# Two-layer transformer with biased and differential attention and gated feed-forward blocks

A Trainium2 kernel in raw Bass, and a series of changes to it. Each change is traced through the code, then its result is given.

Five engine programs run in one block and are ordered only by semaphores; `ttr_done`, `y_done`, `lo_done`, `d_lo`, `qk_done`, `op_done`, `d_done`, `y_out0` and `y_out1` start at 1, so most waits on them carry `1 +`. For each head and query tile, `qk` on the Tensor engine writes scores into `S_BANK[m]`, `ttr` on Vector adds `BIAS` and writes `E0` or `E1` with its row minimum, and `exp` on ACT exponentiates in place. `turn` transposes the normalised tile into `T_BANK`, `hi` and `lo` split it into `AT`, and `pv` accumulates against `VS` in `PV_BANK`. ACT stores the results to `y_dram`, from which `out_projection` reloads them through `YL` and adds into `X`. `ffn` streams gate, up and down weights, with `DR` as the single buffer for the down tiles.

## The inputs

The reference program's inputs, by name, type and shape:

~~~text
x: float32 [1, 1024, 1024]
a0_norm: float32 [1024]
a0_w_in: float32 [1024, 3072]
a0_w_out: float32 [1024, 1024]
a0_rpb: float32 [8, 15, 31]
f0_norm: float32 [1024]
f0_w_gate: float32 [1024, 2816]
f0_w_up: float32 [1024, 2816]
f0_w_down: float32 [2816, 1024]
a1_norm: float32 [1024]
a1_w_qkv: float32 [1024, 3072]
a1_w_out: float32 [1024, 1024]
a1_lam_q1: float32 [64]
a1_lam_k1: float32 [64]
a1_lam_q2: float32 [64]
a1_lam_k2: float32 [64]
a1_subln: float32 [128]
f1_norm: float32 [1024]
f1_w_gate: float32 [1024, 2816]
f1_w_up: float32 [1024, 2816]
f1_w_down: float32 [2816, 1024]
final_norm: float32 [1024]
~~~

## The kernel

This version passes the check below. Parts that the changes do not touch are left out, as marked.

~~~python
import math
import numpy as np
import concourse.bass as bass
from concourse import mybir
D = 1024
T = 1024
KC = D // 128
DH = 64
F = 2816
FT = F // 128
NP = 8
NQ = T // 128
RMS_EPS = 1e-6
SUBLN_EPS = 1e-5
LAM_INIT = 0.8 - 0.6 * math.exp(-0.3)
GRID, ROWS, COLS = 64, 8, 16
BIG = 1e30
BIAS_W = T + (NQ - 1) * 128
EDGE_ROWS, MID_ROWS = 14, 10
TAB_B = (EDGE_ROWS + MID_ROWS) * GRID
PROJ = 3 * NP
W_ATTN = [0, PROJ + KC + 2 * FT]
W_OUT = [w + PROJ for w in W_ATTN]
W_FFN = [w + KC for w in W_OUT]
N_STRIPS = 2 * (PROJ + KC + 2 * FT)
def key_tiles(kind, n):
    if kind != "B":
        return 0, NQ
    lo = max(0, min(2 * n - ROWS // 2, 2 * NQ - ROWS))
    hi = max(0, min(2 * n + 1 - ROWS // 2, 2 * NQ - ROWS)) + ROWS
    return lo // 2, (hi + 1) // 2 - lo // 2
def bias_start(kind, n):
    if kind != "B":
        return 128 * (NQ - 1 - n)
    first = 2 * key_tiles("B", n)[0] - 2 * n
    if key_tiles("B", n)[1] == 5:
        return (EDGE_ROWS + first + 4) * GRID
    return (first + 6) * GRID
def build(nc, x_in, wstrips, wdown, gains, subln, lams, ali_a, ali_c, tab_b, out):
    f32, f32r = mybir.dt.float32, mybir.dt.float32r
    ALU, ACT = mybir.AluOpType, mybir.ActivationFunctionType
    place = [-(-nc.sbuf_base // 64) * 64]
    def sb(name, shape, dt=f32):
        size = int(np.prod(shape[1:])) * 4
        t = nc.alloc_sbuf_tensor_at(name, shape, dt, offset=place[0])
        place[0] += -(-size // 32) * 32
        return t
    HH = sb("HH", [128, KC, T], f32r)
    HL = sb("HL", [128, KC, T], f32r)
    RSTD = sb("RSTD", [128, T])
    WS = sb("WS", [128, 2, 2, 1024], f32r)
    WR = sb("WR", [128, 2, 512])
    IDENT = sb("IDENT", [128, 128])
    ONES = sb("ONES", [128, 128])
    GAIN = sb("GAIN", [128, 5, KC])
    SUBG = sb("SUBG", [128, 2])
    NEGLAM = sb("NEGLAM", [128, 4])
    EPS = sb("EPS", [128, 2])
    ST = sb("ST", [128, 2, 8])
    region = place[0]
    XY = sb("XY", [128, 4, 128], f32r)
    KS = sb("KS", [128, 2, 2, T], f32r)
    QR = sb("QR", [128, 2, T])
    VS = sb("VS", [128, 2, NQ, 256], f32r)
    BIAS = sb("BIAS", [128, 2, 2, BIAS_W])
    AT = sb("AT", [128, 2, NQ, 2, 256], f32r)
    E0 = sb("E0", [128, T])
    E1 = sb("E1", [128, 2, T])
    YS = sb("YS", [128, 2, 256])
    assert place[0] <= nc.sbuf_usable_end
    place[0] = region
    X = sb("X", [128, KC, T])
    SQ = sb("SQ", [128, 2, T])
    ACC = sb("ACC", [128, T])
    shared = place[0]
    LV = sb("LV", [128, 4, DH])
    LP = sb("LP", [128, 2, DH])
    place[0] = shared
    YL = sb("YL", [128, 2, T])
    YH = sb("YH", [128, KC, T], f32r)
    YO = sb("YO", [128, KC, T], f32r)
    assert place[0] <= nc.sbuf_usable_end
    place[0] = shared
    DR = sb("DR", [128, 1024])
    DS = sb("DS", [128, 2, 1024], f32r)
    SIL = sb("SIL", [128, T])
    UT = sb("UT", [128, T])
    PROD = sb("PROD", [128, T])
    AH = sb("AH", [128, T], f32r)
    AL = sb("AL", [128, T], f32r)
    y_dram = nc.dram_tensor("y_scratch", [KC, 128, T], f32, kind="Internal").ap()
    x_dram = nc.dram_tensor("x_scratch", [128, KC, T], f32, kind="Internal").ap()
    PS = nc.alloc_psum_tensor("PS", [128, 8, 512], f32)
    S_BANK, T_BANK, PV_BANK, FILL_BANK = (0, 2), 4, 6, 7
    G_BANK, U_BANK, D_BANK, SSQ_BANK = 0, 2, 4, 4
    def banks(a, n, w=512):
        return PS[:, a:a + n, 0:w].rearrange("p a b -> p (a b)")
    def f(ap):
        return ap.bitcast(f32)
    S = {}
    for name in ("ones_ready ident_ready gains_full consts_ready lam_ready acc_zero "
# ... lines 102 to 104 left out
                 "fill_done fill_evac kmul_done khi_done tv_done vhi_done vlo_done "
                 "xy_act xy_dve bias_full0 bias_full1 bneg_done qk_done ttr_done exp_done rec_done "
                 "p0_ready p1_ready c1_ready escaled t_done hi_done lo_done pv_done y_copy y_done "
                 "y_out0 y_out1 yl_full0 yl_full1 yhi_done ylo_done ysq_done yssq_done ysqrt_done yrec_done ynorm_done "
                 "dve_passed pool_passed op_done op_free g_done u_done gmul_done sil_done umul_done prod_done ahi_done alo_done "
                 "d_full d_hi d_lo d_done d_free xy_zero out_ready out_full").split():
        S[name] = nc.alloc_semaphore(name)
    def unit(P, n, m, kind):
        return 8 * P + 2 * (n // 2) + m if kind != "C" else 64 + 4 * (P - 8) + n // 2
    def t_count(P, n, m, kind):
        return 16 * P + 2 * n + m + 1 if kind != "C" else 128 + 8 * (P - 8) + n + 1
    def iterations(eng, body, head, layer):
# ... lines 117 to 131 left out
    FILLS = [(0, 0, 24), (1, 0, 24), (2, 0, 24), (3, 0, 12), (3, 12, 24), (4, 0, 24), (5, 0, 12), (5, 12, 24)]
    EVAC_AT = {1: 0, 2: 1, 3: 2, 5: 3, 6: 4}
    TV_AT = {2: 0, 4: 1}
    SPLIT_AT = {0: 4, 3: 5, 6: 6}
    def w_base(P):
        return 3 * P if not isinstance(P, int) or P < 8 else W_ATTN[1] + 3 * (P - 8)
    def strip_of(P, layer):
        return 3 * P if layer == 0 else 3 * P + (W_ATTN[1] - 24)
    def sync_program(e):
        def raw(w):
            for x in range(2):
                if not (isinstance(w, int) and w == 0):
                    e.wait_ge(S["w_lo"], 2 * w + x - 1)
                e.dma_start(WR[:, x, :], wstrips[w, x]).then_inc(S[f"raw_full{x}"], 16)
        def load_x(src):
            for c in range(4):
                e.dma_start(X[:, 2 * c:2 * c + 2, :], src[:, 2 * c:2 * c + 2, :]).then_inc(S[f"x_full{c}"], 16)
        def bias(P, par, kind):
            e.wait_ge(S["ttr_done"], 1 + 16 * (P - 1) if not isinstance(P, int) or P else 1)
            if kind == "C":
                e.dma_start(BIAS[:, par, 0, :], ali_c[P - 8]).then_inc(S[f"bias_full{par}"], 16)
            else:
                src, w = (ali_a, BIAS_W) if kind == "A" else (tab_b, TAB_B)
                pair = P if kind == "A" else P - 4
                e.dma_start(BIAS[:, par, :, 0:w], src[pair]).then_inc(S[f"bias_full{par}"], 16)
        def attention(layer):
            P0 = 8 * layer
            kind = "AC"[layer]
            w0 = strip_of(P0, layer)
            raw(w0 + 2)
            e.wait_ge(S["rstd_done"], 2 * layer + 1)
            bias(P0, 0, kind)
            raw(w0 + 3)
            raw(w0 + 4)
            def body(P, par, kind, nxt, looks):
                if nxt is None:
                    return
                w = strip_of(P, layer)
                raw(w + 5)
                if nxt != "AB":
                    bias(P + 1, 1 - par, nxt)
                raw(w + 6)
                raw(w + 7)
            if layer == 0:
                with e.Fori(0, 2) as i:
                    for par in range(2):
                        P = 2 * i + par
                        w = strip_of(P, layer)
                        raw(w + 5)
                        e.wait_ge(S["ttr_done"], 1 + 16 * P)
                        e.dma_start(BIAS[:, 1 - par, :, :], ali_a[P + 1]).then_inc(S[f"bias_full{1 - par}"], 16)
                        raw(w + 6)
                        raw(w + 7)
                for P in range(4, 8):
                    body(P, P % 2, "B", "B" if P < 7 else None, True)
            else:
                iterations(e, body, lambda *a: None, 1)
        def out_projection(o):
            last = 8 * o + 7
            kind = "BC"[o]
            e.wait_ge(S["y_out0"], 1 + 16 * (32 if o == 0 else 48))
            e.wait_ge(S["y_out1"], 1 + 16 * (32 if o == 0 else 48))
            for k in range(KC):
                if k >= 2:
                    e.wait_ge(S["ylo_done"], 8 * o + k - 1)
                e.dma_start(YL[:, k % 2, :], y_dram[k]).then_inc(S[f"yl_full{k % 2}"], 16)
                if k == 1:
                    load_x(x_in if o == 0 else x_dram)
            with e.Fori(0, KC // 2) as i:
                for b in range(2):
                    raw(W_OUT[o] + 2 * i + b + 2)
        def ffn(n):
            e.wait_ge(S["op_done"], 1 + 16 * (n + 1))
            def body(t, last=False):
                w = W_FFN[n] + 2 * t
                e.wait_ge(S["d_lo"], 1 + FT * n + t)
                e.dma_start(DR[:, :], wdown[FT * n + t]).then_inc(S["d_full"], 16)
                if not last:
                    raw(w + 2)
                    raw(w + 3)
            with e.Fori(0, FT - 1) as t:
                body(t)
            body(FT - 1, last=n == 1)
        e.dma_start(GAIN[:, :, :], gains).then_inc(S["gains_full"], 16)
        e.dma_start(LV[:, :, :], lams.partition_broadcast(128)).then_inc(S["gains_full"], 16)
        e.dma_start(SUBG[:, 0:1], subln).then_inc(S["gains_full"], 16)
        for c in range(2):
            e.dma_start(X[:, 2 * c:2 * c + 2, :], x_in[:, 2 * c:2 * c + 2, :]).then_inc(S[f"x_full{c}"], 16)
        for x in range(2):
            e.dma_start(WR[:, x, :], wstrips[0, x]).then_inc(S[f"raw_full{x}"], 16)
        for c in range(2, 4):
            e.dma_start(X[:, 2 * c:2 * c + 2, :], x_in[:, 2 * c:2 * c + 2, :]).then_inc(S[f"x_full{c}"], 16)
        raw(1)
        attention(0)
        out_projection(0)
        ffn(0)
        e.wait_ge(S["d_free"], 4 + 16 * FT)
        e.dma_start(x_dram, X[:, :, :]).then_inc(S["x_saved"], 16)
        e.wait_ge(S["x_saved"], 16)
# ... lines 231 to 251 left out
        def head(P, par, kind):
            norm1(P, 0, kind)
        def body(P, par, kind, nxt, looks):
            for n in range(NQ):
                if n < NQ - 1:
                    norm1(P, n + 1, kind)
                elif looks:
                    norm1(P + 1, 0, kind)
        iterations(e, body, head, 0)
    def act_program(e):
        def w_split(w, slot, used=None):
            if used:
                e.wait_ge(S[used[0]], used[1])
            for x in range(2):
                e.wait_ge(S[f"raw_full{x}"], 16 * w + 16)
                e.activation(WS[:, slot, 0, 512 * x:512 * x + 512], WR[:, x, :], ACT.Copy).then_inc(S["w_hi"], 1)
        def prep_chunk(N, j, b):
            if not (isinstance(j, int) and 8 * N + j < 1):
                e.wait_ge(S["sadd"], 8 * N + j - 1)
            e.activation(SQ[:, b, :], X[:, j, :], ACT.Square).then_inc(S["sq_done"], 1)
            if N < 4:
                e.activation(HH[:, j, :], X[:, j, :], ACT.Copy, scale=GAIN[:, N, bass.ds(j, 1)]).then_inc(S["xhi_done"], 1)
        def root(N):
            e.wait_ge(S["ssq_done"], N + 1)
            e.activation(RSTD[:, :], banks(SSQ_BANK, 2), ACT.Sqrt, scale=1.0 / D, bias=EPS[:, 0:1]).then_inc(S["sqrt_done"], 1)
        def xy(P, par, n):
            e.wait_ge(S["fill_evac"], 6 * P + (5 if n < 4 else 6))
            e.wait_ge(S["qk_done"], 1 + 16 * P + 2 * n)
            q = QR[:, par, 128 * n:128 * n + 128]
            e.activation(XY[0:64, 0, :], q[0:64], ACT.Copy).then_inc(S["xy_act"], 1)
            e.activation(XY[64:128, 1, :], q[64:128], ACT.Copy).then_inc(S["xy_act"], 1)
        def exp(P, n, m, kind):
            k0, nk = key_tiles(kind, n)
            e.wait_ge(S["ttr_done"], 1 + 16 * P + 2 * n + m + 1)
            t = (E0[:, 0:128 * nk] if m == 0 else E1[:, n % 2, 0:128 * nk])
            e.activation(t, t, ACT.Exp, scale=-1.0, bias=ST[:, n % 2, m:m + 1],
                         accum_out=ST[:, n % 2, 2 + m:3 + m]).then_inc(S["exp_done"], 1)
        def escale(P, n):
            e.wait_ge(S["c1_ready"], 8 * P + n + 1 - 64)
            e.activation(E1[:, n % 2, :], E1[:, n % 2, :], ACT.Copy, scale=ST[:, n % 2, 6:7]).then_inc(S["escaled"], 1)
        def khi(P, par, kk):
            e.wait_ge(S["kmul_done"], 2 * P + kk + 1)
            c = 512 * kk
            e.activation(KS[0:64, par, 0, c:c + 512], PS[0:64, FILL_BANK, :], ACT.Copy).then_inc(S["khi_done"], 1)
            e.activation(KS[64:128, par, 1, c:c + 512], PS[64:128, FILL_BANK, :], ACT.Copy).then_inc(S["khi_done"], 1)
        def vhi(P, par, vv, kind):
            e.wait_ge(S["tv_done"], 2 * P + vv + 1)
            if kind == "C":
                dst = VS[:, par, 4 * vv:4 * vv + 4, 0:128]
                src = PS[:, PV_BANK, :].rearrange("p (k d) -> p k d", k=4)
            else:
                dst = VS[:, par, 4 * vv:4 * vv + 4, :].rearrange("p k (m s d) -> p k m s d", m=2, s=2)[:, :, :, 0, :]
                src = PS[:, PV_BANK, :].rearrange("p (k m d) -> p k m d", k=4, m=2)
            e.activation(dst, src, ACT.Copy).then_inc(S["vhi_done"], 1)
        def hi(P, n, m, kind):
            k0, nk = key_tiles(kind, n)
            b = m if kind != "C" else (n // 2) % 2
            e.wait_ge(S["t_done"], t_count(P, n, m, kind))
            e.wait_ge(S["pv_done"], unit(P, n, m, kind) + 1)
            c = 128 * (n % 2)
            e.activation(AT[:, b, k0:k0 + nk, 0, c:c + 128],
                         banks(T_BANK, 2)[:, 0:128 * nk].rearrange("p (k q) -> p k q", k=nk),
                         ACT.Copy).then_inc(S["hi_done"], 1)
        def y_copy(P, n, m, kind):
            u = unit(P, n, m, kind)
            e.wait_ge(S["pv_done"], u + 3)
            e.wait_ge(S[f"y_out{m}"], 1 + 64 * P + 16 * (n // 2))
            e.activation(YS[0:64, m, :], PS[64:128, PV_BANK, 0:256], ACT.Copy).then_inc(S["y_copy"], 1)
        def y_dma(P, n, m, kind):
            e.wait_ge(S["y_done"], 1 + unit(P, n, m, kind) + 1)
            c = 256 * (n // 2)
            if kind == "C":
                b = (n // 2) % 2
                e.dma_start(y_dram[P - 8, :, c:c + 256], YS[:, b, :]).then_inc(S[f"y_out{b}"], 16)
            else:
                e.dma_start(y_dram[P, 64 * m:64 * m + 64, c:c + 256], YS[0:64, m, :]).then_inc(S[f"y_out{m}"], 16)
        def attention(layer):
            P0, kind = 8 * layer, "AC"[layer]
            w0 = strip_of(P0, layer)
            w_split(w0 + 1, 1, ("u_done", FT * layer) if layer else None)
            w_split(w0 + 2, 0, ("fill_done", 6 * P0 + 2))
            vhi(P0, 0, 0, kind)
            khi(P0, 0, 0)
            vhi(P0, 0, 1, kind)
            khi(P0, 0, 1)
            w_split(w0 + 3, 1, ("fill_done", 6 * P0 + 4))
            def start(P, par, kind):
# ... lines 339 to 344 left out
            def body(P, par, kind, nxt, looks):
                w = strip_of(P, layer)
                for n in range(NQ):
                    after = n + 1 if n < NQ - 1 else 8
                    go = n < NQ - 1 or looks
                    Pn, nn, parn = (P, n + 1, par) if n < NQ - 1 else (P + 1, 0, 1 - par)
                    if nxt and EVAC_AT.get(n) in (2, 3):
                        khi(P + 1, 1 - par, EVAC_AT[n] - 2)
                    hi(P, n, 0, kind)
                    if go:
                        exp(Pn, nn, 0, kind)
                    if n < NQ - 2:
                        xy(P, par, n + 2)
                    elif looks:
                        xy(P + 1, 1 - par, n - 6)
                    if kind != "C":
                        hi(P, n, 1, kind)
                    if go:
                        exp(Pn, nn, 1, kind)
                        if kind == "C":
                            escale(Pn, nn)
                    if nxt and n in TV_AT:
                        vhi(P + 1, 1 - par, TV_AT[n], kind)
                    if n % 2 and kind != "C":
                        y_copy(P, n, 0, kind)
                    if nxt and n in SPLIT_AT:
                        w_split(w + SPLIT_AT[n], (par + SPLIT_AT[n]) % 2, ("fill_done", 6 * P + {0: 6, 3: 8, 6: 10}[n]))
                    if n % 2:
                        if kind != "C":
                            y_copy(P, n, 1, kind)
                            y_dma(P, n, 0, kind)
                        y_dma(P, n, 1 if kind != "C" else 0, kind)
            iterations(e, body, start, layer)
        def out_projection(o):
            for k in range(KC):
                b = k % 2
                e.wait_ge(S[f"yl_full{b}"], 16 * (4 * o + k // 2 + 1))
                if o == 0:
                    e.activation(YH[:, k, :], YL[:, b, :], ACT.Copy).then_inc(S["yhi_done"], 1)
                else:
                    if k >= 2:
                        e.wait_ge(S["ynorm_done"], k - 1)
                    e.activation(SQ[:, b, :], YL[:, b, :], ACT.Square).then_inc(S["ysq_done"], 1)
                    e.wait_ge(S["yssq_done"], k + 1)
                    e.activation(SQ[:, b, :], banks(SSQ_BANK, 2), ACT.Sqrt, scale=1.0 / 128,
                                 bias=EPS[:, 1:2]).then_inc(S["ysqrt_done"], 1)
                    e.wait_ge(S["ynorm_done"], k + 1)
                    e.activation(YH[:, k, :], YL[:, b, :], ACT.Copy).then_inc(S["yhi_done"], 1)
            N = 2 * o + 1
            e.wait_ge(S["fill_done"], 48 * (o + 1))
            with e.Fori(0, KC // 2) as i:
                for b in range(2):
                    j = 2 * i + b
                    w_split(W_OUT[o] + j + 1, (b + 1) % 2, ("op_done", 1 + 16 * o + 2 * j))
                    e.wait_ge(S["op_free"], 16 * o + 2 * j + 2 + 4)
                    prep_chunk(N, j, b)
            root(N)
        def ffn(n):
            def body(t, first=False, last=False, final=False):
                TT = FT * n + t
                if not first:
                    e.wait_ge(S["d_full"], 16 * TT)
                    e.wait_ge(S["d_done"], 1 + 16 * (TT - 1))
                    e.activation(DS[:, 0, :], DR[:, :], ACT.Copy).then_inc(S["d_hi"], 1)
                    e.wait_ge(S["prod_done"], TT)
                    e.activation(AH[:, :], PROD[:, :], ACT.Copy).then_inc(S["ahi_done"], 1)
                if not last:
                    w_split(W_FFN[n] + 2 * t + 1, 1, ("op_done", 1 + 16 * (n + 1)) if first else ("u_done", TT))
                    e.wait_ge(S["gmul_done"], TT + 1)
                    e.activation(SIL[:, :], banks(G_BANK, 2), ACT.Silu).then_inc(S["sil_done"], 1)
                    if not final:
                        w_split(W_FFN[n] + 2 * t + 2, 0, ("g_done", TT + 1))
            body(0, first=True)
            with e.Fori(1, FT - 1) as t:
                body(t)
            body(FT - 1, final=n == 1)
            body(FT, last=True)
            N = 2 * n + 2
            for j in range(KC):
                e.wait_ge(S["d_free"], 4 + 16 * (FT * (n + 1) - 1) + 2 * j + 2)
                prep_chunk(N, j, j % 2)
            root(N)
        w_split(0, 0)
        for name in ("y_out0", "y_out1"):
            e.sem_inc(S[name], 1)
        e.wait_ge(S["lam_ready"], 2)
# ... lines 431 to 443 left out
    def dve_program(e):
        def w_split(w, slot):
            for x in range(2):
                e.wait_ge(S["w_hi"], 2 * w + x + 1)
                c = 512 * x
                e.tensor_tensor(WS[:, slot, 1, c:c + 512], WR[:, x, :], f(WS[:, slot, 0, c:c + 512]),
                                ALU.subtract).then_inc(S["w_lo"], 1)
# ... lines 451 to 454 left out
        def prep_chunk(N, j, b):
            e.wait_ge(S["sq_done"], 8 * N + j + 1)
            e.wait_ge(S["acc_zero"], N + 1)
            if not (isinstance(j, int) and 8 * N + j == 0):
                e.wait_ge(S["sadd"], 8 * N + j)
            e.tensor_tensor(ACC[:, :], ACC[:, :], SQ[:, b, :], ALU.add).then_inc(S["sadd"], 1)
            if N < 4:
                e.wait_ge(S["xhi_done"], 8 * N + j + 1)
                e.scalar_tensor_tensor(out=HL[:, j, :], in0=X[:, j, :], scalar=GAIN[:, N, bass.ds(j, 1)],
                                       in1=f(HH[:, j, :]), op0=ALU.mult, op1=ALU.subtract).then_inc(S["xlo_done"], 1)
# ... lines 465 to 491 left out
                src = PS[:, PV_BANK, :].rearrange("p (k d) -> p k d", k=4)
            else:
                v = VS[:, par, 4 * vv:4 * vv + 4, :].rearrange("p k (m s d) -> p k m s d", m=2, s=2)
                dst, high = v[:, :, :, 1, :], v[:, :, :, 0, :]
                src = PS[:, PV_BANK, :].rearrange("p (k m d) -> p k m d", k=4, m=2)
            e.tensor_tensor(dst, src, f(high), ALU.subtract).then_inc(S["vlo_done"], 1)
        def xy(P, par, n):
            e.wait_ge(S["fill_evac"], 6 * P + (5 if n < 4 else 6))
            e.wait_ge(S["qk_done"], 1 + 16 * P + 2 * n)
            q = QR[:, par, 128 * n:128 * n + 128]
            e.tensor_copy(XY[64:128, 0, :], q[0:64])
            e.tensor_copy(XY[0:64, 1, :], q[64:128])
            e.wait_ge(S["xy_act"], 16 * P + 2 * n + 2)
            e.tensor_tensor(XY[0:64, 2, :], q[0:64], f(XY[0:64, 0, :]), ALU.subtract)
            e.tensor_tensor(XY[64:128, 3, :], q[64:128], f(XY[64:128, 1, :]), ALU.subtract).then_inc(S["xy_dve"], 1)
        def ttr(P, par, n, m, kind):
            k0, nk = key_tiles(kind, n)
            e.wait_ge(S["qk_done"], 1 + 16 * P + 2 * n + m + 1)
            c = bias_start(kind, n)
            t = (E0[:, 0:128 * nk] if m == 0 else E1[:, n % 2, 0:128 * nk])
            e.sem_inc(S["dve_passed"], 1)
            e.tensor_tensor_reduce(out=t, in0=banks(S_BANK[m], 2)[:, 0:128 * nk],
                                   in1=BIAS[:, par, m if kind != "C" else 0, c:c + 128 * nk],
                                   scale=1.0, scalar=3e38, op0=ALU.add, op1=ALU.min,
                                   accum_out=ST[:, n % 2, m:m + 1]).then_inc(S["ttr_done"], 1)
        def recip(P, n, m):
            e.wait_ge(S["exp_done"], 16 * P + 2 * n + m + 1)
            e.reciprocal(ST[:, n % 2, 4 + m:5 + m], ST[:, n % 2, 2 + m:3 + m]).then_inc(S["rec_done"], 1)
        def norm0(P, n, kind):
            k0, nk = key_tiles(kind, n)
            e.wait_ge(S["rec_done"], 16 * P + 2 * n + 1)
            e.tensor_scalar(E0[:, 0:128 * nk], E0[:, 0:128 * nk], ST[:, n % 2, 4:5], None,
                            ALU.mult).then_inc(S["p0_ready"], 1)
        def factors(P, n):
            e.wait_ge(S["exp_done"], 16 * P + 2 * n + 2)
            e.reciprocal(ST[:, n % 2, 4:6], ST[:, n % 2, 2:4]).then_inc(S["rec_done"], 1)
            e.wait_ge(S["rec_done"], 128 + 8 * P + n + 1 - 64)
            e.tensor_tensor(ST[:, n % 2, 6:7], ST[:, n % 2, 5:6], NEGLAM[:, 2:3], ALU.mult).then_inc(S["c1_ready"], 1)
        def combine(P, n):
            e.wait_ge(S["escaled"], 8 * P + n + 1 - 64)
            e.scalar_tensor_tensor(out=E0[:, :], in0=E0[:, :], scalar=ST[:, n % 2, 4:5], in1=E1[:, n % 2, :],
                                   op0=ALU.mult, op1=ALU.add).then_inc(S["p0_ready"], 1)
        def lo(P, n, m, kind):
            k0, nk = key_tiles(kind, n)
            b = m if kind != "C" else (n // 2) % 2
            e.wait_ge(S["hi_done"], t_count(P, n, m, kind))
            c = 128 * (n % 2)
            e.tensor_tensor(AT[:, b, k0:k0 + nk, 1, c:c + 128],
                            banks(T_BANK, 2)[:, 0:128 * nk].rearrange("p (k q) -> p k q", k=nk),
                            f(AT[:, b, k0:k0 + nk, 0, c:c + 128]), ALU.subtract).then_inc(S["lo_done"], 1)
        def y_add(P, n, m, kind):
            if kind == "C":
                b = (n // 2) % 2
                e.wait_ge(S["pv_done"], unit(P, n, m, kind) + 3)
                e.wait_ge(S[f"y_out{b}"], 1 + 16 * (32 + 2 * (P - 8) + n // 4))
                e.tensor_copy(YS[:, b, :], PS[:, PV_BANK, 0:256]).then_inc(S["y_done"], 1)
            else:
                e.wait_ge(S["y_copy"], unit(P, n, m, kind) + 1)
                e.tensor_tensor(YS[0:64, m, :], PS[0:64, PV_BANK, 0:256], YS[0:64, m, :],
                                ALU.add).then_inc(S["y_done"], 1)
        def bias_ready(P, par, kind):
            e.wait_ge(S[f"bias_full{par}"], 8 * P - 8 * par + 16)
        def negate(P, par):
            bias_ready(P, par, "B")
            for m in range(2):
                e.tensor_scalar(BIAS[:, par, m, 0:TAB_B], BIAS[:, par, m, 0:TAB_B], -1.0, None,
                                ALU.mult).then_inc(S["bneg_done"], 1)
        def attention(layer):
            P0, kind = 8 * layer, "AC"[layer]
            w0 = strip_of(P0, layer)
            w_split(w0 + 1, 1)
            if layer:
# ... lines 564 to 576 left out
            def softmax(P, par, n, kind):
                ttr(P, par, n, 0, kind)
                ttr(P, par, n, 1, kind)
# ... lines 580 to 594 left out
            def body(P, par, kind, nxt, looks):
                w = strip_of(P, layer)
                for n in range(NQ):
                    go = n < NQ - 1 or looks
                    Pn, nn, parn = (P, n + 1, par) if n < NQ - 1 else (P + 1, 0, 1 - par)
                    if n in EVAC_AT and nxt:
# ... lines 601 to 637 left out
        def out_projection(o):
            for k in range(KC):
                b = k % 2
                if o == 1:
                    e.wait_ge(S["ysqrt_done"], k + 1)
                    e.reciprocal(SQ[:, b, :], SQ[:, b, :]).then_inc(S["yrec_done"], 1)
                    e.wait_ge(S["yrec_done"], k + 1)
                    e.scalar_tensor_tensor(out=YL[:, b, :], in0=YL[:, b, :], scalar=SUBG[:, 1:2], in1=SQ[:, b, :],
                                           op0=ALU.mult, op1=ALU.mult).then_inc(S["ynorm_done"], 1)
                e.wait_ge(S["yhi_done"], 8 * o + k + 1)
                e.tensor_tensor(YO[:, k, :], YL[:, b, :], f(YH[:, k, :]), ALU.subtract).then_inc(S["ylo_done"], 1)
            N = 2 * o + 1
            zero_acc(N)
            for c in range(4):
                e.wait_ge(S[f"x_full{c}"], 16 * (o + 2))
            with e.Fori(0, KC // 2) as i:
                for b in range(2):
                    j = 2 * i + b
                    w_split(W_OUT[o] + j + 1, (b + 1) % 2)
                    for h in range(2):
                        e.wait_ge(S["op_done"], 1 + 16 * o + 2 * j + h + 1)
                        xs = X[:, j, 512 * h:512 * h + 512]
                        e.tensor_tensor(xs, PS[:, 2 * b + h, :], xs, ALU.add).then_inc(S["op_free"], 1)
                    prep_chunk(N, j, b)
            root(N)
        def ffn(n):
            def body(t, first=False, last=False, final=False):
                TT = FT * n + t
                if not first:
                    e.wait_ge(S["u_done"], TT)
                    e.tensor_tensor(UT[:, :], banks(U_BANK, 2), RSTD[:, :], ALU.mult).then_inc(S["umul_done"], 1)
                    e.wait_ge(S["d_hi"], TT)
                    e.tensor_tensor(DS[:, 1, :], DR[:, :], f(DS[:, 0, :]), ALU.subtract).then_inc(S["d_lo"], 1)
                    e.wait_ge(S["sil_done"], TT)
                    e.wait_ge(S["umul_done"], TT)
                    e.tensor_tensor(PROD[:, :], SIL[:, :], UT[:, :], ALU.mult).then_inc(S["prod_done"], 1)
                    e.wait_ge(S["ahi_done"], TT)
                    e.tensor_tensor(AL[:, :], PROD[:, :], f(AH[:, :]), ALU.subtract).then_inc(S["alo_done"], 1)
                if not last:
                    w_split(W_FFN[n] + 2 * t + 1, 1)
                for ev in range(16):
                    if not first:
                        e.wait_ge(S["d_done"], 1 + 16 * (TT - 1) + ev + 1)
                        xs = X[:, ev // 2, 512 * (ev % 2):512 * (ev % 2) + 512]
                        e.tensor_tensor(xs, PS[:, D_BANK + ev % 4, :], xs, ALU.add).then_inc(S["d_free"], 1)
                    if ev == 5 and not last:
                        e.wait_ge(S["g_done"], TT + 1)
                        g = banks(G_BANK, 2)
                        e.tensor_tensor(g, g, RSTD[:, :], ALU.mult).then_inc(S["gmul_done"], 1)
                    if ev == 8 and not last and not final:
                        w_split(W_FFN[n] + 2 * t + 2, 0)
            body(0, first=True)
            with e.Fori(1, FT - 1) as t:
                body(t)
            body(FT - 1, final=n == 1)
            body(FT, last=True)
            N = 2 * n + 2
            zero_acc(N)
            for j in range(KC):
                prep_chunk(N, j, j % 2)
            root(N)
# ... lines 699 to 709 left out
        e.tensor_scalar(NEGLAM[:, 2:3], NEGLAM[:, 3:4], -LAM_INIT, None, ALU.add).then_inc(S["consts_ready"], 1)
        for name in ("ttr_done", "y_done", "lo_done", "d_lo"):
            e.sem_inc(S[name], 1)
        e.sem_inc(S["op_free"], 4)
# ... lines 714 to 727 left out
    def pe_program(e):
# ... lines 729 to 738 left out
        def fill(P, k, a, b, layer, prep=None):
# ... lines 740 to 745 left out
            for g in range(a, b):
                c, part = g // 3, g % 3
                if h == 0 and g in (0, 12):
                    e.wait_ge(S["w_lo"], 2 * w + 1 + g // 12)
                if prep is not None and part == 0:
                    e.wait_ge(S["xlo_done"], 8 * prep + c + 1)
                wt = WS[:, slot, 1 if part == 2 else 0, 128 * c:128 * c + 128]
                xt = (HL if part == 1 else HH)[:, c, 512 * h:512 * h + 512]
                last = e.matmul(ps, wt, xt, start=g == 0, stop=g == 23)
            if b == 24:
                last.then_inc(S["fill_done"], 1)
        fill_par = [0]
        def tv(P, par, vv, kind):
            e.wait_ge(S["fill_evac"], 6 * P + vv + 1)
            for k in range(4):
                c = 512 * vv + 128 * k
                last = e.transpose(PS[:, PV_BANK, 128 * k:128 * k + 128], QR[:, par, c:c + 128], IDENT[:, :])
            last.then_inc(S["tv_done"], 1)
        def qk(P, par, n, kind, fresh=False):
            k0, nk = key_tiles(kind, n)
            e.wait_ge(S["xy_dve"], 8 * P + n + 1)
            for m in range(2):
                e.wait_ge(S["ttr_done"], 1 + 16 * P + (0 if fresh else 2 * n + m - 1))
                for c in range(0, nk, 4):
                    wd = 128 * min(4, nk - c)
                    k = 128 * (k0 + c)
                    ps = PS[:, S_BANK[m] + c // 4, 0:wd]
                    e.matmul(ps, XY[:, m, :], KS[:, par, m, k:k + wd], start=True, stop=False)
                    last = e.matmul(ps, XY[:, 2 + m, :], KS[:, par, m, k:k + wd], start=False, stop=True)
                last.then_inc(S["qk_done"], 1)
        def turn(P, n, m, kind):
            k0, nk = key_tiles(kind, n)
            e.wait_ge(S["p0_ready" if m == 0 else "p1_ready"], 8 * P + n + 1)
            e.wait_ge(S["lo_done"], 1 + t_count(P, n, m, kind) - 1)
            src = E0 if m == 0 else E1[:, n % 2, :]
            for k in range(nk):
                last = e.transpose(PS[:, T_BANK + k // 4, 128 * (k % 4):128 * (k % 4) + 128],
                                   src[:, 128 * k:128 * k + 128], IDENT[:, :])
            last.then_inc(S["t_done"], 1)
        def pv(P, par, n, m, kind):
            b = m if kind != "C" else (n // 2) % 2
            u = unit(P, n, m, kind)
            e.wait_ge(S["lo_done"], 1 + t_count(P, n, m, kind))
            e.wait_ge(S["y_done"], 1 + u)
            e.wait_ge(S["vlo_done"], 2 * P + 2)
            a0, na = key_tiles(kind, n - 1)
            b0, nb = key_tiles(kind, n)
            both = list(range(max(a0, b0), min(a0 + na, b0 + nb)))
            tiles = [(k, 0, 256) for k in both]
            tiles += [(k, 0, 128) for k in range(a0, a0 + na) if k not in both]
            tiles += [(k, 128, 256) for k in range(b0, b0 + nb) if k not in both]
            todo = []
            for k, lo_, hi_ in tiles:
                if kind == "C":
                    passes = [(0, 0), (0, 1), (128, 0)]
                    todo += [(VS[:, par, k, v:v + 128], AT[:, b, k, p, lo_:hi_], lo_, hi_) for v, p in passes]
                else:
                    v = VS[:, par, k, 128 * m:128 * m + 128]
                    todo += [(v, AT[:, b, k, p, lo_:hi_], lo_, hi_) for p in range(2)]
            for i, (v, p, lo_, hi_) in enumerate(todo):
                last = e.matmul(PS[:, PV_BANK, lo_:hi_], v, p, start=i == 0, stop=i == len(todo) - 1)
            last.then_inc(S["pv_done"], 1)
        def attention(layer):
            P0, kind, N = 8 * layer, "AC"[layer], 2 * layer
            fill_par[0] = 0
            if layer:
                e.wait_ge(S["d_free"], 4 + 16 * FT)
            fill(P0, 0, 0, 24, layer, prep=N)
            ssq(N)
# ... lines 815 to 821 left out
            def start(P, par, kind):
                qk(P, par, 0, kind, fresh=True)
            def body(P, par, kind, nxt, looks):
                fill_par[0] = 1 - par
                for n in range(NQ):
                    turn(P, n, 0, kind)
                    if n < NQ - 1:
                        qk(P, par, n + 1, kind)
                    elif looks:
                        qk(P + 1, 1 - par, 0, kind)
                    k, a, b = FILLS[n]
                    third = (b - a) // 3
                    if nxt:
                        fill(P + 1, k, a, a + third, layer)
                    if kind != "C":
                        turn(P, n, 1, kind)
                    if nxt:
                        fill(P + 1, k, a + third, a + 2 * third, layer)
                    if nxt and n in TV_AT:
                        e.wait_ge(S["y_done"], 1 + unit(P, n, 0, kind))
                        tv(P + 1, 1 - par, TV_AT[n], kind)
                    if n % 2:
                        if nxt and n - 1 in TV_AT:
                            e.wait_ge(S["vlo_done"], 2 * (P + 1) + TV_AT[n - 1] + 1)
                        pv(P, par, n, 0, kind)
                    if nxt:
                        fill(P + 1, k, a + 2 * third, b, layer)
                    if n % 2 and kind != "C":
                        pv(P, par, n, 1, kind)
            iterations(e, body, start, layer)
        def out_projection(o):
            if o == 1:
                for k in range(KC):
                    e.wait_ge(S["ysq_done"], k + 1)
                    if k:
                        e.wait_ge(S["ysqrt_done"], k)
                    for h in range(2):
                        last = e.matmul(PS[:, SSQ_BANK + h, :], ONES[:, :], SQ[:, k % 2, 512 * h:512 * h + 512],
                                        start=True, stop=True)
                    last.then_inc(S["yssq_done"], 1)
            with e.Fori(0, KC // 2) as i:
                for b in range(2):
                    j = 2 * i + b
                    w = W_OUT[o] + j
                    for h in range(2):
                        ps = PS[:, 2 * b + h, :]
                        e.wait_ge(S["op_free"], 16 * o + 2 * j + h + 1)
                        for k in range(KC):
                            if h == 0 and k % 4 == 0:
                                e.wait_ge(S["w_lo"], 2 * w + 1 + k // 4)
                            if h == 0 and b == 0:
                                e.wait_ge(S["ylo_done"], 8 * o + k + 1)
                            last = three(ps, WS[:, b, 0, 128 * k:128 * k + 128], WS[:, b, 1, 128 * k:128 * k + 128],
                                         YH[:, k, 512 * h:512 * h + 512], YO[:, k, 512 * h:512 * h + 512],
                                         k == 0, k == KC - 1)
                        last.then_inc(S["op_done"], 1)
        def ffn(n):
            N = 2 * n + 1
            def body(t, first=False, last=False):
                TT = FT * n + t
# ... lines 882 to 885 left out
                for step in range(16):
                    if not last:
                        gate, h, c0 = step < 8, (step // 4) % 2, 2 * (step % 4)
                        slot = 0 if gate else 1
# ... lines 890 to 904 left out
                        if step in (7, 15):
                            mm.then_inc(S["g_done" if gate else "u_done"], 1)
                    if not first and step >= 4:
                        until = 16 if step == 15 else (step - 3) * 16 // 12
                        while e_next < until:
                            ev = e_next
                            if ev == 0:
                                e.wait_ge(S["alo_done"], TT)
                                e.wait_ge(S["d_lo"], 1 + TT)
                                e.wait_ge(S["rstd_done"], N + 1)
                            e.wait_ge(S["d_free"], 16 * (TT - 1) + ev + 1)
# ... lines 916 to 921 left out
            body(0, first=True)
            with e.Fori(1, FT) as t:
                body(t)
            body(FT, last=True)
        e.wait_ge(S["ident_ready"], 2)
        e.sem_inc(S["pv_done"], 2)
        for name in ("qk_done", "op_done", "d_done"):
            e.sem_inc(S[name], 1)
        attention(0)
# ... lines 931 to 938 left out
        def _(e):
            sync_program(e)
        @block.gpsimd
        def _(e):
            pool_program(e)
        @block.scalar
        def _(e):
            act_program(e)
        @block.vector
        def _(e):
            dve_program(e)
        @block.tensor
        def _(e):
            pe_program(e)
def tables():
    p = np.arange(128)[:, None]
    d = np.abs(np.arange(BIAS_W)[None, :] - 128 * (NQ - 1) - p)
    slopes = np.exp2(-np.arange(1, 9, dtype=np.float64))
    count = sum(((d % dil == 0) & (d <= win // 2)).astype(int) for win, dil in ((128, 1), (512, 4), (2048, 16)))
    fixed = np.where(count > 0, -np.log(np.maximum(count, 1)), BIG)
    a = slopes[:, None, None] * d[None] + fixed[None]
# ... lines 960 to 982 left out
def kernel(x, a0_norm, a0_w_in, a0_w_out, a0_rpb, f0_norm, f0_w_gate, f0_w_up, f0_w_down,
# ... lines 984 to 990 left out
    def gate_up(g, u):
        s = np.stack([strips(n(g), range(0, F, 128)), strips(n(u), range(0, F, 128))], axis=1)
        return s.reshape(2 * FT, 2, 128, 512)
    cols = list(range(0, D, 128))
    wstrips = np.concatenate([
        strips(n(a0_w_in), order0), strips(n(a0_w_out), cols), gate_up(f0_w_gate, f0_w_up),
        strips(n(a1_w_qkv), order1), strips(n(a1_w_out), cols), gate_up(f1_w_gate, f1_w_up)])
    wdown = np.concatenate([n(f0_w_down), n(f1_w_down)]).reshape(2 * FT, 128, D)
    gains = np.stack([n(g).reshape(KC, 128).T for g in (a0_norm, f0_norm, a1_norm, f1_norm, final_norm)], axis=1)
    lams = np.stack([n(a1_lam_q1), n(a1_lam_k1), n(a1_lam_q2), n(a1_lam_k2)])
# ... lines 1001 to 1014 left out
    aps = [nc.dram_tensor(k, list(v.shape), mybir.dt.from_np(v.dtype), kind="ExternalInput").ap()
           for k, v in arrays.items()]
    out = nc.dram_tensor("out", [128, KC, T], mybir.dt.float32, kind="ExternalOutput").ap()
# ... lines 1018 to 1022 left out
~~~

## The check

Each version is built for the chip and then run in the instruction-level simulator with its race detector on. The run must end, and the outputs must be finite and agree with the reference within bounds. A version can fail by a data race (a PSUM bank conflict among them), a semaphore race, a deadlock, NaN or inf, wrong values, a read of memory that it has not written, or a refusal by the build. The simulator fills memory that was never written with NaN and refuses most reads of bytes that still belong to an earlier tile.

## Change 1, to the kernel above

~~~diff
--- before.py
+++ after.py
@@ -147,7 +147,7 @@
             for c in range(4):
                 e.dma_start(X[:, 2 * c:2 * c + 2, :], src[:, 2 * c:2 * c + 2, :]).then_inc(S[f"x_full{c}"], 16)
         def bias(P, par, kind):
-            e.wait_ge(S["ttr_done"], 1 + 16 * (P - 1) if not isinstance(P, int) or P else 1)
+            e.wait_ge(S["ttr_done"], 16 * (P - 1) if not isinstance(P, int) or P else 0)
             if kind == "C":
                 e.dma_start(BIAS[:, par, 0, :], ali_c[P - 8]).then_inc(S[f"bias_full{par}"], 16)
             else:
@@ -178,7 +178,7 @@
                         P = 2 * i + par
                         w = strip_of(P, layer)
                         raw(w + 5)
-                        e.wait_ge(S["ttr_done"], 1 + 16 * P)
+                        e.wait_ge(S["ttr_done"], 16 * P)
                         e.dma_start(BIAS[:, 1 - par, :, :], ali_a[P + 1]).then_inc(S[f"bias_full{1 - par}"], 16)
                         raw(w + 6)
                         raw(w + 7)
@@ -189,8 +189,8 @@
         def out_projection(o):
             last = 8 * o + 7
             kind = "BC"[o]
-            e.wait_ge(S["y_out0"], 1 + 16 * (32 if o == 0 else 48))
-            e.wait_ge(S["y_out1"], 1 + 16 * (32 if o == 0 else 48))
+            e.wait_ge(S["y_out0"], 16 * (32 if o == 0 else 48))
+            e.wait_ge(S["y_out1"], 16 * (32 if o == 0 else 48))
             for k in range(KC):
                 if k >= 2:
                     e.wait_ge(S["ylo_done"], 8 * o + k - 1)
@@ -765,7 +765,7 @@
             k0, nk = key_tiles(kind, n)
             e.wait_ge(S["xy_dve"], 8 * P + n + 1)
             for m in range(2):
-                e.wait_ge(S["ttr_done"], 1 + 16 * P + (0 if fresh else 2 * n + m - 1))
+                e.wait_ge(S["ttr_done"], 1 + 16 * P if fresh else 16 * P + 2 * n + m - 1)
                 for c in range(0, nk, 4):
                     wd = 128 * min(4, nk - c)
                     k = 128 * (k0 + c)
~~~

The change lowers by one the `ttr_done` thresholds in `bias` and the layer-0 loop of `sync_program`, the `y_out0`/`y_out1` thresholds in `out_projection`, and the non-fresh `ttr_done` threshold in `qk`. Two things are to be checked: whether every `ttr` reading a `BIAS` half has finished before the DMA refills it, and whether every `y_dram` write has landed before the `YL` loads read it.

In layer 0, `raw(w + 5)` with w = 3P stands before every `BIAS` load for head P + 1. It waits `w_lo` >= 6P + 10, so strip 3P + 4 has been split. ACT makes its part of that split at n = 0 of head P, behind `exp(P, 1, 1)`, whose wait asks `ttr_done` >= 16P + 5. The half being refilled was last read by head P - 1, whose `ttr` calls end at 16P + 1. The loads stay ordered.

`y_out0` starts at 1, and `y_dma` adds 16 four times per head, so 32 DMAs over 8 heads bring it to 513. The new wait asks 16 * 32 = 512, which is 497 + 15. The Trainium skill (DMA: Bandwidth & Descriptors) states that each engine posts its own +1 after its own data, and that only the full 16 shows everything has landed. A store of 64 rows runs on 16 engines, four rows each. SP can pass with one engine's four rows still on their way to `y_dram`, from the last store. The `YL` loads have no other wait on these stores.

Verdict: it fails with a semaphore race.

Result: the version failed with a semaphore race.

~~~text
SemaphoreRace: SP (I-300) waits for semaphore $148 y_out0 >= 512, which can be met part-way through Activation (I-2151) (incremented it to 433), Activation (I-2194) (incremented it to 449), Activation (I-2232) (incremented it to 465), Activation (I-2270) (incremented it to 481), Activation (I-2308) (incremented it to 497), Activation (I-2334) (incremented it to 513): on hardware the wait may pass before all of it has landed.
~~~

## Change 2, to the kernel above

~~~diff
--- before.py
+++ after.py
@@ -147,7 +147,7 @@
             for c in range(4):
                 e.dma_start(X[:, 2 * c:2 * c + 2, :], src[:, 2 * c:2 * c + 2, :]).then_inc(S[f"x_full{c}"], 16)
         def bias(P, par, kind):
-            e.wait_ge(S["ttr_done"], 1 + 16 * (P - 1) if not isinstance(P, int) or P else 1)
+            e.wait_ge(S["ttr_done"], 1 + 16 * (P - 1) if not isinstance(P, int) or P else 0)
             if kind == "C":
                 e.dma_start(BIAS[:, par, 0, :], ali_c[P - 8]).then_inc(S[f"bias_full{par}"], 16)
             else:
@@ -765,7 +765,7 @@
             k0, nk = key_tiles(kind, n)
             e.wait_ge(S["xy_dve"], 8 * P + n + 1)
             for m in range(2):
-                e.wait_ge(S["ttr_done"], 1 + 16 * P + (0 if fresh else 2 * n + m - 1))
+                e.wait_ge(S["ttr_done"], 1 + 16 * P if fresh else 16 * P + 2 * n + m - 1)
                 for c in range(0, nk, 4):
                     wd = 128 * min(4, nk - c)
                     k = 128 * (k0 + c)
~~~

The change lowers the `ttr_done` threshold in `bias` from 1 to 0 for the first head, and by one in the non-fresh case of `qk`. Two things are to be checked: whether the first `BIAS` load starts only after earlier users of its bytes have finished, and whether `ttr` has finished reading `S_BANK[m]` for the previous tile before `qk` overwrites it.

`BIAS` begins 43,008 bytes past `region`. `ACC` lies at 40,960 to 45,056, with `LV` and `LP` behind it, so the first load covers half of `ACC` and both of these. The 1 it used to await comes only from Vector's `e.sem_inc(S[name], 1)`, which no `ttr` precedes. SP has already passed `raw(w0 + 2)`, which needs `w_lo` >= 4, the end of `w_split(w0 + 1, 1)` in Vector's later `attention`. The wait on `rstd_done` still stands before the load. The lowered wait removes no order.

On PE, `turn(P, n, 0, kind)` precedes `qk` for the next tile, also at n = 7. It waits `p0_ready` >= 8P + n + 1. For A and B that comes from `norm0`, behind `recip`, `exp(P, n, 0)` and `ttr(P, n, 0)`. `softmax` issues both `ttr` calls together, so `norm0` is behind both on a strict FIFO queue (the Trainium skill, PSUM — Partial Sum Buffer). For C, `combine` follows `factors`, which waits `exp_done` >= 16P + 2n + 2. Both score banks have been read before `qk` writes.

Verdict: it passes the check.

Result: the version passed the check.

## Change 3, to the kernel above

~~~diff
--- before.py
+++ after.py
@@ -147,7 +147,7 @@
             for c in range(4):
                 e.dma_start(X[:, 2 * c:2 * c + 2, :], src[:, 2 * c:2 * c + 2, :]).then_inc(S[f"x_full{c}"], 16)
         def bias(P, par, kind):
-            e.wait_ge(S["ttr_done"], 1 + 16 * (P - 1) if not isinstance(P, int) or P else 1)
+            e.wait_ge(S["ttr_done"], 16 * (P - 1) if not isinstance(P, int) or P else 0)
             if kind == "C":
                 e.dma_start(BIAS[:, par, 0, :], ali_c[P - 8]).then_inc(S[f"bias_full{par}"], 16)
             else:
@@ -178,7 +178,7 @@
                         P = 2 * i + par
                         w = strip_of(P, layer)
                         raw(w + 5)
-                        e.wait_ge(S["ttr_done"], 1 + 16 * P)
+                        e.wait_ge(S["ttr_done"], 16 * P)
                         e.dma_start(BIAS[:, 1 - par, :, :], ali_a[P + 1]).then_inc(S[f"bias_full{1 - par}"], 16)
                         raw(w + 6)
                         raw(w + 7)
~~~

The change lowers by one the `ttr_done` thresholds before the `BIAS` loads, both in `bias` and in the layer-0 loop of `sync_program`. Two things are to be checked: whether the loop's DMA into `BIAS[:, 1 - par]` starts only after the previous head's last `ttr` has read that half, and whether the same ordering holds for the loads that `bias` issues for later heads.

The loop's load for head P + 1 fills the half that head P - 1 read last. That head's sixteenth `ttr` brings `ttr_done` to 16P + 1, so a wait for 16P alone could pass one `ttr` short. The line before it is `raw(w + 5)` with w = 3P, whose second wait is `w_lo` >= 6P + 10. Vector reaches that count by splitting strip 3P + 4, after ACT's `w_hi`. ACT makes its split at n = 0 of head P, behind `exp(P, 1, 1)` on a strict FIFO queue. That `exp` waits `ttr_done` >= 16P + 5, so every read by head P - 1 is over.

In `body`, `bias(P + 1, 1 - par, nxt)` stands behind the same `raw(w + 5)`. `strip_of` keeps three strips per head in layer 1, so the chain gives 16P + 5 there too, against 16P + 1 needed. Of the two starting calls, head 0 follows no `ttr`, and head 8 comes after the `y_out` waits of `out_projection(0)`, which need all of layer 0. Both keep their `rstd_done` wait.

Verdict: it passes the check.

Result: the version passed the check.

## Change 4, to the kernel above

~~~diff
--- before.py
+++ after.py
@@ -765,7 +765,7 @@
             k0, nk = key_tiles(kind, n)
             e.wait_ge(S["xy_dve"], 8 * P + n + 1)
             for m in range(2):
-                e.wait_ge(S["ttr_done"], 1 + 16 * P + (0 if fresh else 2 * n + m - 1))
+                e.wait_ge(S["ttr_done"], 1 + 16 * P if fresh else 16 * P + 2 * n + m - 1)
                 for c in range(0, nk, 4):
                     wd = 128 * min(4, nk - c)
                     k = 128 * (k0 + c)
~~~

The change lowers the `ttr_done` threshold in `qk` by one when `fresh` is false and leaves the fresh threshold as it was. Two things are to be checked: whether `ttr` for the previous tile has finished reading `S_BANK[1]` before the `m == 1` matmuls overwrite it, and whether the `m == 0` matmuls are likewise ordered after the last read of `S_BANK[0]`, including across heads.

`ttr(P, n, 1)` brings `ttr_done` to 16P + 2n + 3, and `qk(P, n + 1)` with m = 1 now waits only for 16P + 2n + 2. The PE `body` calls `turn(P, n, 0, kind)` before that `qk`, and `turn` waits `p0_ready` >= 8P + n + 1. For kinds A and B, `norm0` posts it, behind `recip`, which needs `exp(P, n, 0)` and so `ttr(P, n, 0)`. `softmax` issues the two `ttr` calls back to back, so `recip` and `norm0` stand behind both on Vector's strict FIFO queue. For kind C, `combine` posts it after `escaled`, which rests on `factors` and its wait `exp_done` >= 16P + 2n + 2, that is, on `ttr(P, n, 1)`. `S_BANK[1]` has been read.

With m = 0 the wait is 16P + 2n + 1, one short of `ttr(P, n, 0)`, and the same `p0_ready` contains that `ttr`. Across heads, `turn(P, 7, 0, kind)` precedes `qk(P + 1, 1 - par, 0, kind)` in the n = 7 pass. `S_BANK[0]` is ordered there too.

Verdict: it passes the check.

Result: the version passed the check.
